# A change to a kernel

A Trainium2 kernel in raw Bass. Each change is traced through the code before it is run; then its result is given, and at the end why.

## The inputs

From the reference program:

~~~python
D_MODEL = 1024
BATCH = 1
SEQ = 512
DEPTH = 1
ATTN_HEADS = 8
HEAD_DIM = 64
ATTN_WIDTH = ATTN_HEADS * HEAD_DIM
CONV_GROUPS = 8
CONV_CH = D_MODEL - ATTN_WIDTH
MIX_WIDTH = ATTN_WIDTH + CONV_CH
IN_COLS = 3 * ATTN_WIDTH + 2 * CONV_CH
CONV_KERNEL = 31
MOBA_BLOCK = 256
MOBA_TOPK = 3
Q_CHUNK = 128
NUM_BUCKETS = 32
MAX_DISTANCE = 128
D_FF = -(-8 * D_MODEL // (3 * 256)) * 256
RMS_EPS = 1e-6
LN_EPS = 1e-5
NEG_INF = -1e30
ATTN_SCALE = HEAD_DIM ** -0.5
DEPTH_2 = 2
ROT_DIM = HEAD_DIM // 4
ROPE_THETA = 500000.0
Q_BLOCK = 128
EPS = 1e-6
FOX_HEADS = D_MODEL // (2 * HEAD_DIM)
FOX_WIDTH = FOX_HEADS * HEAD_DIM
FOX_FGATE_BIAS = 3.0
DIFF_V_DIM = 2 * HEAD_DIM
DIFF_HEADS = D_MODEL // (2 * DIFF_V_DIM)
DIFF_WIDTH = DIFF_HEADS * DIFF_V_DIM
DSA_HEADS = D_MODEL // (2 * HEAD_DIM)
DSA_NOPE = HEAD_DIM - ROT_DIM
DSA_WIDTH = DSA_HEADS * HEAD_DIM
DSA_KV_RANK = 128
IDX_HEADS = 4
IDX_DIM = 64
IDX_TOPK_MAX = 256
SB_HEADS = D_MODEL // (2 * HEAD_DIM)
D_FF_2 = 2816
def setup_inputs(seed=0):
    out = dict(first_inputs(seed))
    for name, value in second_inputs(seed + 1).items():
        if name != "x":
            out[name + "_2"] = value
    return out
def setup_inputs(seed=0):
    import zlib
    import numpy as np
    out = dict(_drawn_inputs(seed))
    spreads = {}
    factors = {'mix_norm_g': 3.44,
     'conv_ln_g': 2.782,
     'ffn_norm_g': 3.068,
     'ffn_norm_2': 2.965,
     'final_norm_2': 8.077,
     'ev_fgate_b_2': 26.624,
     'ev_subln_2': 4.281,
     'od_kv_norm_2': 8.0,
     'ffn_conv_b_2': 2.908}
    for name, (base, spread) in spreads.items():
        noise = np.random.default_rng([zlib.crc32(name.encode()), seed]).standard_normal(out[name].shape)
        drawn = base * np.exp(spread * noise) if base else spread * noise
        out[name] = __import__('jax').numpy.asarray(drawn.astype(out[name].dtype))
    for name, factor in factors.items():
        out[name] = (out[name] * factor).astype(out[name].dtype)
    return out
~~~

## The kernel

This version passes the check below. Parts that the changes do not touch are left out, as marked.

~~~python
from contextlib import ExitStack
import math
import numpy as np
import concourse.bass as bass
from concourse import mybir
F32 = mybir.dt.float32
F32R = mybir.dt.float32r
BF16 = mybir.dt.bfloat16
I32 = mybir.dt.int32
ALU = mybir.AluOpType
ACT = mybir.ActivationFunctionType
AX = mybir.AxisListType
P = 128
S = 512
D = 1024
DC = D // P
HD = 64
# ... lines 18 to 21 left out
TAPS = 31
PADL = TAPS - 1
# ... lines 24 to 27 left out
SCALE = HD ** -0.5
# ... lines 29 to 35 left out
PHASES = [("in1", 10), ("out1", 4), ("up1", FC), ("down1", 12),
          ("in2", 13), ("out2", 4), ("up2", FC), ("down2", 12),
          ("in3", 11), ("out3", 4), ("up3", FC), ("down3", 12)]
BASE, PAIR = {}, {}
_n = _o = 0
for _name, _k in PHASES:
    BASE[_name], PAIR[_name] = _n, _o
# ... lines 43 to 48 left out
for _name, _k in [("gain", 8 * DC), ("conv_w", 4 * TAPS), ("conv_b", 4), ("ln_g", 4), ("ln_b", 4),
# ... lines 50 to 55 left out
FILLS = [("norm0", 8, 8), ("att1", 8, 4), ("norm1", 8, 8), ("norm3", 8, 8), ("att2", 8, 4),
# ... lines 57 to 68 left out
UPDATE = {"out1": 0, "down1": 1, "norm2": 2, "out2": 3, "down2": 4, "out3": 5, "down3": 6, "norm7": 7}
QKV = {"in1": 0, "in2": 6, "in3": 19}
def bank_free():
    free = {}
    for name, k in PHASES:
        for j in range(4 if name.startswith("down") else k):
            o = PAIR[name] + j
            if name in ("out1", "out2", "out3", "down1", "down2", "down3"):
                free[o] = ("x", DC * UPDATE[name] + 2 * j + 2)
            elif name == "in1":
                free[o] = ("glu", j + 1) if j < 4 else ("qkv", j - 3)
            elif name in ("in2", "in3"):
                free[o] = ("qkv", QKV[name] + j + 1)
# ... lines 82 to 87 left out
def plan_units():
    units, n, m, k = {1: [], 2: [], 3: []}, 0, 0, 0
    for group, (t, kind, p) in enumerate((t, kind, p) for t, kind in KINDS for p in range(4)):
        m = 0 if p == 0 else m
        for qt in range(QT):
            u = Unit()
            u.t, u.kind, u.p, u.qt, u.w = t, kind, p, qt, P * (qt + 1)
            u.n, u.m, u.group, u.first, u.last = n, m, group, qt == 0, qt == QT - 1
            n, m, k = n + 1, m + 1, k + (kind != "sb")
# ... lines 97 to 99 left out
KINDS = ((1, "moba"), (2, "diff"), (2, "fox"), (3, "sb"), (3, "dsa"))
UNITS = plan_units()
AHEAD = 3
def filler_steps():
    plan, step = {}, 0
    for i in range(-AHEAD, 24):
        count = 2 if i < 21 or i == 23 else 3
        plan[i] = [(6 + (step + k) // 8, (step + k) % 8) for k in range(count)]
        step += count
# ... lines 109 to 115 stand in the diff
    return [UNITS[t][i:i + 16] for i in range(0, len(UNITS[t]), 16)]
SEMS = (
    "consts", "add0", "pos_in", "bias_in", "rows_out", "bias_out", "fg_out", "nc_in",
    "whi", "wlo", "slab",
# ... lines 120 to 123 left out
    "pad", "glu_g", "glu", "taps", "ln_sum", "ln_act", "ln_dve", "brow_mm", "brow_ev", "masks",
    "rope_dve", "rope_act",
    "qkv", "rot", "rope_t", "rope_c", "rope", "fg_ev", "fg_act", "fg_dve", "cq_mm", "cq_ev", "age", "dec",
# ... lines 127 to 132 left out
def build(nc, weights, vectors, x_in, positions, bias_rows, buckets, uk, uv,
          squares, ramp, out):
    ctx = ExitStack()
    decay_dram = nc.dram_tensor("decay_rows_scratch", (HEADS, S), F32, kind="Internal").ap()
    rows_dram = nc.dram_tensor("bias_rows_scratch", (HEADS, 640), F32, kind="Internal").ap()
    with ctx:
# ... lines 139 to 166 left out
        ring1, pT1, qk1, v1, bias_t, cu, cacc, brow, bb, oh = area(
            *[(n + "1", s, d) for n, s, d in common],
            ("qk1", [P, 8, S], F32), ("v1", [P, QT, 512], F32), ("bias_t", [P, HEADS, S], F32),
# ... lines 170 to 184 left out
        QK = {1: qk1, 2: qk2, 3: qk3}
        V = {1: v1, 2: v2, 3: v3}
        ps = ctx.enter_context(nc.psum_tensor("ps", [P, 8, 512], F32))
        BX, BT, BO = 3, 4, 6
        KEYS = (1, 2, 3, 0)
        LOGIT_BANK, LOGIT_TILE = (7, 4, 5, 6), (0, 1, 2, 4)
        def lane_rows(lane):
            return slice(HD * lane, HD * lane + HD)
# ... lines 193 to 205 stand in the diff
        landed = [ctx.enter_context(nc.semaphore(f"s_landed{j}")) for j in range(2)]
        s_x = [ctx.enter_context(nc.semaphore(f"s_x_in{c}")) for c in range(DC)]
        s_out = ctx.enter_context(nc.semaphore("s_out"))
# ... lines 209 to 228 left out
        def _(pool):
            def wait(name, value):
                pool.wait_ge(sem[name], value)
# ... lines 232 to 250 left out
            for c in range(1, 6):
                for squares_in, first, total, name in (("sq", 0, 3, "acc2"), ("sq3", 2, 5, "acc3")):
# ... lines 253 to 255 left out
                    step = 2 if name == "acc3" else 1
                    nc.gpsimd.tensor_tensor(tmp[:, total, :], tmp[:, first if c == 1 else total, :],
                                            tmp[:, first + step * (c % 2), :], ALU.add).then_inc(sem[name], 1)
# ... lines 259 to 266 left out
            for u in runs_of(2)[1]:
# ... lines 268 to 280 left out
            wait("slab", BASE["in3"])
# ... lines 282 to 285 left out
        def _(pe):
            def wait(name, value):
                pe.wait_ge(sem[name], value)
# ... lines 289 to 292 left out
            def feature_major(slot, bank, hi, lo, k0, nk, start, stop, fill=None, halves=(0, 1), at=0):
                for k in range(nk):
                    if fill is not None:
                        fill(k0 + k)
                    for half in halves:
                        c = (at + k) * 256 + half * P
                        wh, wl = w_hi[:, slot, c:c + P], w_lo[:, slot, c:c + P]
                        dst = ps[:, bank + half, :]
                        pe.matmul(dst, wh, hi[:, k0 + k, :], start=start and k == 0, stop=False)
                        pe.matmul(dst, wh, lo[:, k0 + k, :], start=False, stop=False)
                        last = pe.matmul(dst, wl, hi[:, k0 + k, :], start=False,
                                         stop=stop and k == nk - 1)
                return last
            def token_major(slot, bank):
                for t in range(QT):
                    dst = ps[:, bank + t // 2, (t % 2) * 256:(t % 2) * 256 + 256]
                    for k in range(DC):
# ... lines 310 to 313 left out
                        last = pe.matmul(dst, al, w_hi[:, slot, c:c + 256], start=False, stop=k == DC - 1)
                return last
            def in_fill(name):
                return lambda k: wait("alo", LOWS[name] + k + 1)
            def project(name, j, fill=None, halves=(0, 1), tokens=False):
                n, o = BASE[name] + j, PAIR[name] + j
                slab_waits(n, o)
                bank = 2 * (o % 2)
                if tokens:
                    last = token_major(n % 2, bank)
                else:
                    last = feature_major(n % 2, bank, a_hi, a_lo, 0, DC, True, True, fill, halves)
                last.then_inc(sem["slab"], 1)
# ... lines 327 to 329 left out
            def last_out(name):
                n, o = BASE[name] + 3, PAIR[name] + 3
                slab_waits(n, o)
                for k in range(DC):
                    last = feature_major(n % 2, 2 * (o % 2), a_hi, a_lo, k, 1, k == 0, k == DC - 1, at=k)
                    last.then_inc(sem["afree" if k < DC - 1 else "slab"], 1)
# ... lines 336 to 339 left out
            def out_half(name, j, k0, fill=lambda k: None):
                n, o = BASE[name] + j, PAIR[name] + j
                if k0 == 0:
                    slab_waits(n, o)
                for k in range(k0, k0 + 4):
                    fill(k)
                    for half in range(2):
# ... lines 347 to 351 left out
                        last = pe.matmul(dst, wl, a_hi[:, k, :], start=False, stop=k == DC - 1)
                if k0:
                    last.then_inc(sem["slab"], 1)
            def out_proj(name, fill):
                wait("oev", UNITS[int(fill[-1])][-1].group + 1)
                wait("alo", LOWS[fill] + (4 if fill != "att3" else 0))
                for j in range(3):
                    project(name, j)
                last_out(name)
            def ffn_up(name, norm, k):
                project(name, 0, in_fill(norm))
                late_sum(k)
                project(name, 1)
                free, value = BANK_FREE[PAIR[name]]
                with pe.Fori(0, FC // 2 - 1) as i:
                    for j in range(2):
                        n = BASE[name] + 2 + j
# ... lines 369 to 371 left out
                        feature_major(n % 2, 2 * (o % 2), a_hi, a_lo, 0, DC, True, True
                                      ).then_inc(sem["slab"], 1)
# ... lines 374 to 377 left out
            def ffn_down(name, f, k):
                for p in range(4):
                    k0 = 0
                    for t, nk in enumerate(DOWN_K):
                        n = BASE[name] + 3 * p + t
# ... lines 383 to 387 left out
                        feature_major(n % 2, 2 * (o % 2), h_hi, h_lo, k0, nk, t == 0, t == 2,
                                      fill).then_inc(sem["slab"], 1)
# ... lines 390 to 396 left out
            def rotate(t, r, chunk):
                if r >= 2:
                    wait("rope_t", r - 1)
                pe.matmul(ps[:, BT + r % 2, :], rotm, QK[t][:, chunk, :], start=True,
# ... lines 401 to 407 stand in the diff
                if u.kind == "diff" and u.first:
# ... lines 409 to 414 stand in the diff
                    f = lane_rows(lane)
                    if u.kind == "dsa":
                        qq, kk = qk3[f, 4 + u.p, q], qk3[f, KEYS[u.p], 0:u.w]
                    else:
                        c = 8 if u.kind in ("diff", "sb") else 0
                        qq, kk = QK[u.t][f, c + u.p, q], QK[u.t][f, c + 4 + u.p, 0:u.w]
                    m = pe.matmul(lane_scores(u, lane), qq, kk, start=True, stop=u.kind != "sb")
                    if u.kind != "sb":
                        m.then_inc(sem["sc"], 1)
                if u.kind == "sb":
# ... lines 425 to 427 left out
            def turn(u):
                for lane in lanes_of(u):
                    diff = u.kind == "diff"
                    wait("pr", 2 * u.n + (2 if diff else lane + 1))
                    if u.n >= 1:
                        wait("pt", 2 * (u.n - 1) + (2 if diff else lane + 1))
                    if u.kind == "fox" and u.m == 3 and lane:
# ... lines 435 to 438 left out
                    m.then_inc(sem["tr"], 2 if diff else 1)
            def values(u):
# ... lines 441 to 446 stand in the diff
                if u.kind == "diff" and u.m == 0:
                    wait("rtok", 1)
                    wait("cq_ev", 1)
                q = slice(u.qt * P, (u.qt + 1) * P)
                for b in range(u.qt + 1):
                    for lane in lanes_of(u):
                        h = 2 * u.p + lane
                        p = PT[u.t][:, (2 * u.n + lane) % 4, b * P:(b + 1) * P]
                        if u.kind == "diff":
                            vv, dst = v2[:, b, 512 + u.p * P:512 + (u.p + 1) * P], ps[:, BO + u.group % 2, q]
                        else:
                            vv = (v4 if u.kind == "dsa" else V[u.t])[:, b, h * HD:(h + 1) * HD]
# ... lines 459 to 470 left out
            def expand_keys(p):
                if p < 2:
                    wait("v_ev", p + 3)
                else:
# ... lines 475 to 486 stand in the diff
                    for k in range(step % 2 * 4, step % 2 * 4 + 4):
                        c = k * 256
                        ah, al = a_hi[:, k, t * P:(t + 1) * P], a_lo[:, k, t * P:(t + 1) * P]
                        pe.matmul(dst, ah, w_hi[:, n % 2, c:c + 256], start=k == 0, stop=False)
                        pe.matmul(dst, ah, w_lo[:, n % 2, c:c + 256], start=False, stop=False)
                        last = pe.matmul(dst, al, w_hi[:, n % 2, c:c + 256], start=False, stop=k == DC - 1)
                if step == 7:
                    last.then_inc(sem["slab"], 1)
            def attend(run, steps={}):
                n, kind = len(run), run[0].kind
                for i in range(-AHEAD, n + 4):
# ... lines 498 to 504 stand in the diff
                        values(run[i - 1])
                    if 0 <= i - 3 < n and run[i - 3].last and run[i - 3].kind == "diff":
                        h = run[i - 3].p
                        wait("df_sq", h + 1)
                        if i < n and run[i].kind != "diff":
                            wait("pt", 2 * run[i].n + 2)
                        if h:
                            wait("df_ln", h)
                        pe.matmul(ps[:, BT + 1, :], ones, tmp[:, 0, :], start=True, stop=True
                                  ).then_inc(sem["df_sum"], 1)
# ... lines 515 to 529 stand in the diff
                          ).then_inc(sem["ln_sum"], 1)
            wait("oev", UNITS[1][-1].group + 1)
            out_half("out1", 0, 0)
# ... lines 533 to 536 left out
            out_half("out1", 1, 0)
            for j in range(2):
                out_half("out1", j, 4, lambda k: wait("alo", LOWS["att1"] + k - 3))
            project("out1", 2)
            last_out("out1")
# ... lines 542 to 546 left out
            project("in2", 0, in_fill("norm3"), halves=(0,))
# ... lines 548 to 551 left out
            for bank, tiles in ((BT, (3, 0, 1)), (BT + 1, (5, 2, 4))):
                for k, part in enumerate(tiles):
                    pe.matmul(ps[:, bank, :], ones, tmp[:, part, :], start=k == 0, stop=k == 2
                              ).then_inc(sem["sums"], 1)
            for j in range(1, 6):
                project("in2", j, tokens=j >= 5)
# ... lines 558 to 566 left out
                if j >= 2:
                    for r in (2 * (j - 2), 2 * (j - 2) + 1):
                        wait("qkv", QKV["in2"] + j)
                        rotate(2, r, 8 + r)
            attend(UNITS[2], STEPS)
            out_proj("out2", "att2")
# ... lines 573 to 578 left out
            def index_logits(b):
                for h in range(IDXH):
# ... lines 581 to 583 left out
                    elif h == IDXH - 1:
# ... lines 585 to 588 left out
            project("in3", 0, in_fill("norm5"))
            late_sum(5)
            project("in3", 1)
            wait("rstd", ROOT[5])
            token_rows(tmp[:, 5, :])
            wait("qkv", QKV["in3"] + 1)
# ... lines 595 to 599 left out
            project("in3", 2, halves=(0,))
            wait("qkv", QKV["in3"] + 2)
            rotate(3, 10, 2)
            rotate(3, 11, 3)
            project("in3", 3)
# ... lines 605 to 608 left out
            project("in3", 4)
            index_logits(2)
            project("in3", 5)
            index_logits(1)
            project("in3", 6)
# ... lines 614 to 618 left out
            project("in3", 7)
# ... lines 620 to 623 left out
            project("in3", 8)
            expand_keys(0)
            expand_keys(1)
            project("in3", 9, tokens=True)
# ... lines 628 to 630 left out
            wait("qkv", QKV["in3"] + 11)
# ... lines 632 to 638 left out
        def _(act):
            A = nc.scalar
            def wait(name, value):
                act.wait_ge(sem[name], value)
            def split(n):
                if n >= NSLAB:
                    return
                act.wait_ge(landed[n % 2], 16 * (n // 2 + 1))
                if n >= 2:
                    wait("slab", n - 1)
                A.copy(w_hi[:, n % 2, :], raw[:, n % 2, :]).then_inc(sem["whi"], 1)
# ... lines 650 to 661 left out
            def root(k):
# ... lines 663 to 666 left out
                A.activation(tmp[:, 5, :], tmp[:, 4, :], ACT.Exp, scale=-0.5).then_inc(sem["rstd"], 1)
            def parts(name):
                for c in range(DC):
                    wait("u", c + 1)
                    A.copy(a_hi[:, c, :], tmp[:, 2 + c % 2, :]).then_inc(sem["ahi"], 1)
# ... lines 672 to 680 left out
            def high(name, k, c):
                if k in AFREE and c < DC - 1:
                    wait("afree", 7 * AFREE[k] + c + 1)
                elif k in AFREE:
                    wait("slab", BASE[name] + 4)
# ... lines 686 to 688 left out
            def late_down(name, k):
# ... lines 690 to 692 left out
                for p in range(4):
                    split(BASE[name] + 3 * p + 2)
                    split(BASE[name] + 3 * p + 3)
# ... lines 696 to 702 left out
                    split(BASE[name] + 3 * p + 4)
            def squares_twice(c):
# ... lines 705 to 708 left out
                A.activation(tmp[:, 2 + 2 * (c % 2), :], xT[:, c, :], ACT.Square, scale=col("gain", DC * 2 + c)
                             ).then_inc(sem["sq3"], 1)
            def roots_twice():
                wait("sums", SUMS[2])
                A.activation(tmp[:, 4, :], ps[:, BT, :], ACT.Ln, bias=col("eps"), scale=1.0 / D
                             ).then_inc(sem["r23_act"], 1)
                wait("r23_act", 1)
                A.activation(tmp[:, 0, :], tmp[:, 4, :], ACT.Exp, scale=-0.5).then_inc(sem["r23_act"], 1)
                A.activation(tmp[:, 1, :], tmp[:, 4, :], ACT.Exp, scale=-1.0).then_inc(sem["r23_act"], 1)
                wait("r23_dve", 1)
                A.activation(tmp[:, 4, :], tmp[:, 2, :], ACT.Ln, bias=col("eps"), scale=1.0 / D
                             ).then_inc(sem["r23_act"], 1)
                wait("r23_act", 4)
                A.activation(tmp[:, 1, :], tmp[:, 4, :], ACT.Exp, scale=-0.5).then_inc(sem["r23_act"], 1)
            def late_phase(name, k):
                act.preload_act_table_set("natural_log_exp_and_others")
                for p in range(3):
                    squares_of(k, 2 * p)
                    squares_of(k, 2 * p + 1)
                    split(BASE[name] + p + 2)
# ... lines 729 to 732 left out
                split(BASE[name] + 5)
                root(k)
            def ffn_first():
                with act.Fori(0, FC // 2) as i:
                    act.preload_act_table_set("silu_and_others")
                    for j in range(2):
                        n = BASE["up1"] + j
                        act.wait_ge(sem["slab"], i * 2 + (n + 1))
                        act.wait_ge(landed[n % 2], i * 16 + 16 * ((n + 2) // 2 + 1))
                        A.copy(w_hi[:, n % 2, :], raw[:, n % 2, :]).then_inc(sem["whi"], 1)
# ... lines 743 to 745 left out
                        A.copy(h_hi[:, i * 2 + j, :], tmp[:, 3 + j, :]).then_inc(sem["hhi"], 1)
            def ffn_conv(name, f):
                cols = COL["ffn2" if f == 1 else "ffn3"]
                with act.Fori(0, FC // 2) as i:
                    act.preload_act_table_set("silu_and_others")
                    for j in range(2):
                        n, before = BASE[name] + j, FC * (f - 1) + j
                        act.wait_ge(sem["slab"], i * 2 + (n + 1))
                        act.wait_ge(landed[n % 2], i * 16 + 16 * ((n + 2) // 2 + 1))
                        A.copy(w_hi[:, n % 2, :], raw[:, n % 2, :]).then_inc(sem["whi"], 1)
                        for g in (1, 0):
# ... lines 757 to 764 left out
                            A.activation(tmp[:, 3 + j if g else 2, :], tmp[:, g, :], ACT.Identity,
                                         bias=b, scale=w).then_inc(sem["lin"], 1)
# ... lines 767 to 769 left out
                        A.copy(h_hi[:, i * 2 + j, :], tmp[:, 3 + j, :]).then_inc(sem["hhi"], 1)
            def exps(u):
                for lane in range(2):
# ... lines 773 to 775 left out
                    A.activation(e, e, ACT.Exp, bias=stat[:, slot, 0:1], scale=-1.0,
                                 accum_out=stat[:, slot, 1:2]).then_inc(sem["ex"], 1)
            def sticks(u):
                for lane in range(2):
# ... lines 780 to 782 left out
                    A.activation(tmp[:, (2 * u.m + lane) % 6, 0:u.w], lane_scores(u, lane), ACT.Sigmoid, scale=-1.0
# ... lines 784 to 788 left out
            def move(u):
                if u.n >= 2:
                    wait("pv", u.n - 1)
                for lane in lanes_of(u):
                    diff = u.kind == "diff"
# ... lines 794 to 799 stand in the diff
                n, kind = len(run), run[0].kind
                ends = {i: u for i, u in enumerate(run) if u.last}
                for i in range(-AHEAD, n + 6):
                    a = i + AHEAD
                    if a < n:
                        if run[a].kind == "sb":
                            sticks(run[a])
                        else:
                            if run[a] is runs_of(3)[1][0]:
                                act.preload_act_table_set("natural_log_exp_and_others")
                            exps(run[a])
                    norms = {k: ends[i - k] for k in (2, 4) if i - k in ends and ends[i - k].kind == "diff"}
                    if 4 in norms:
                        u = norms[4]
                        wait("df_sum", u.p + 1)
                        A.activation(tmp[:, 0, :], ps[:, BT + 1, :], ACT.Ln, bias=col("eps"),
# ... lines 816 to 827 stand in the diff
                        u = norms[2]
                        wait("pv", u.n + 1)
                        if u.p:
                            wait("oev", u.group)
                        A.activation(tmp[:, 0, :], ps[:, BO + u.group % 2, :], ACT.Square
                                     ).then_inc(sem["df_sq"], 1)
                    if 4 in norms:
# ... lines 835 to 841 stand in the diff
            for c in range(1, DC, 2):
                act.dma_start(xT[:, c, :], x_in[c]).then_inc(s_x[c], 16)
# ... lines 844 to 847 left out
            split(0)
            root(0)
            parts("norm0")
            split(1)
            wait("rope_dve", 7)
            A.activation(sinT[:, :], cosT[:, :], ACT.Sin).then_inc(sem["rope_act"], 1)
            A.activation(tmp[:, 1, :], cosT[:, :], ACT.Abs).then_inc(sem["rope_act"], 1)
# ... lines 855 to 861 stand in the diff
                    if j == 0:
                        wait("rope_act", 3)
                    else:
                        wait("glu", j)
# ... lines 866 to 881 stand in the diff
            wait("ln_sum", 8)
            A.activation(tmp[:, 4, :], ps[:, BT + 1, :], ACT.Ln, bias=col("ln_eps"), scale=1.0 / 512
                         ).then_inc(sem["ln_act"], 1)
            wait("ln_act", 5)
            A.activation(tmp[:, 5, :], tmp[:, 4, :], ACT.Exp, scale=-0.5).then_inc(sem["ln_act"], 1)
            for c in range(4):
                wait("ln_dve", 5 + c)
                A.activation(tmp[:, c, :], cacc[:, c, :], ACT.Silu, bias=col("ln_b", c),
                             scale=col("ln_g", c)).then_inc(sem["ln_act"], 1)
                wait("ln_act", 7 + c)
                A.copy(a_hi[:, 4 + c, :], tmp[:, c, :]).then_inc(sem["ahi"], 1)
            late_phase("out1", 1)
# ... lines 894 to 898 left out
            for j in range(6):
                split(BASE["in2"] + j + 2)
                if j == 0:
# ... lines 902 to 904 left out
                    A.activation(fg[:, 1, :], fg[:, 1, :], ACT.Exp, scale=-1.0).then_inc(sem["fg_act"], 1)
# ... lines 906 to 908 left out
            attend(UNITS[2], FILLED)
            late_phase("out2", 4)
# ... lines 911 to 913 left out
            for j in range(11):
                split(BASE["in3"] + j + 2)
                if j == 2:
                    wait("qkv", QKV["in3"] + 3)
                    A.activation(tmp[:, 2, :], ckv[:, :], ACT.Square).then_inc(sem["kv_sq"], 1)
                if j == 3:
                    wait("kv_sum", 1)
                    A.activation(tmp[:, 4, :], ps[:, 6, :], ACT.Ln, bias=col("eps"), scale=1.0 / RANK
                                 ).then_inc(sem["kv_root"], 1)
                    wait("kv_root", 1)
                    A.activation(tmp[:, 3, :], tmp[:, 4, :], ACT.Exp, scale=-0.5).then_inc(sem["kv_root"], 1)
                if 3 <= j < 6:
                    b = 6 - j
                    for h in range(IDXH):
# ... lines 928 to 931 left out
                        elif h == IDXH - 1:
# ... lines 933 to 935 left out
                if j in (6, 7):
                    for t in (2 * j - 12, 2 * j - 11):
                        wait("v_mm", t + 1)
                        A.copy(v4[:, t, :], ps[:, 6 + t % 2, :]).then_inc(sem["v_ev"], 1)
            attend(UNITS[3])
# ... lines 941 to 945 left out
        def _(dve):
            Vv = nc.vector
            def wait(name, value):
                dve.wait_ge(sem[name], value)
            def split(n):
                if n >= NSLAB:
                    return
                wait("whi", n + 1)
                Vv.tensor_tensor(w_lo[:, n % 2, :], raw[:, n % 2, :], w_hi[:, n % 2, :].bitcast(F32),
                                 ALU.subtract).then_inc(sem["wlo"], 1)
# ... lines 956 to 959 left out
            def normed(k, name):
                split(0)
# ... lines 962 to 977 left out
            def out_phase(name):
                per = 3 if name.startswith("down") else 1
                for p in range(4):
                    for t in range(per):
                        n = BASE[name] + per * p + t
                        if t == per - 1:
                            wait("slab", n + 1)
                            bank = 2 * ((PAIR[name] + p) % 2)
# ... lines 986 to 996 left out
            def add_x(name, p):
                wait("slab", BASE[name] + p + 1)
# ... lines 999 to 1013 left out
            def late_down(name, norm, k):
                for p in range(4):
                    split(BASE[name] + 3 * p + 2)
                    split(BASE[name] + 3 * p + 3)
                    wait("slab", BASE[name] + 3 * p + 3)
# ... lines 1019 to 1034 left out
            def ffn_first():
                with dve.Fori(0, FC // 2) as i:
                    for j in range(2):
                        n, o = BASE["up1"] + j, PAIR["up1"] + j
                        dve.wait_ge(sem["slab"], i * 2 + (n + 1))
# ... lines 1040 to 1055 left out
            def ffn_conv(name, f):
                cols = COL["ffn2" if f == 1 else "ffn3"]
                with dve.Fori(0, FC // 2) as i:
                    for j in range(2):
                        n, o = BASE[name] + j, PAIR[name] + j
                        before = FC * (f - 1) + j
                        dve.wait_ge(sem["slab"], i * 2 + (n + 1))
# ... lines 1063 to 1068 left out
                        for tap in (1, 0):
                            for g in (1, 0):
# ... lines 1071 to 1077 left out
                                step = Vv.scalar_tensor_tensor(out=to, in0=tmp[:, g, 0:S - lag], scalar=w, in1=to,
                                                               op0=ALU.mult, op1=ALU.add)
                                if tap == 1:
                                    step.then_inc(sem["fstep"], 1)
                        step.then_inc(sem["fconv"], 1)
# ... lines 1083 to 1087 left out
            for lo, hi, n in ((0, 1, 9), (0, 2, 9), (0, 3, 9), (0, 4, 4 * TAPS - 27)):
# ... lines 1089 to 1093 left out
            def taps(count):
                for _ in range(count):
                    k = done_taps[0]
                    if k == 4 * TAPS:
                        return
                    c, j = tap_order[k]
                    src = cu[:, c, j:j + S]
                    if j == 0:
                        wait("glu", c + 1)
                        Vv.tensor_scalar(cacc[:, c, :], src, col("conv_w", c * TAPS), col("conv_b", c),
                                         ALU.mult, ALU.add).then_inc(sem["taps"], 1)
                    else:
                        wait("taps", latest[c])
                        Vv.scalar_tensor_tensor(out=cacc[:, c, :], in0=src, scalar=col("conv_w", c * TAPS + j),
                                                in1=cacc[:, c, :], op0=ALU.mult, op1=ALU.add
                                                ).then_inc(sem["taps"], 1)
                    done_taps[0] += 1
                    latest[c] = k + 1
            def move_features(name, j, dst, scale, halves=2, pair=None):
                n, o = BASE[name] + j, PAIR[name] + j
                wait("slab", n + 1)
                bank = 2 * (o % 2 if pair is None else pair)
                rows = (r23[:, :] if name == "in2" else tmp[:, 5, :]).unsqueeze(1).to_broadcast([P, halves, S])
                Vv.scalar_tensor_tensor(out=dst, in0=ps[:, bank:bank + halves, :], scalar=scale, in1=rows,
                                        op0=ALU.mult, op1=ALU.mult).then_inc(sem["qkv"], 1)
            def move_tokens(name, j, v, c0, pair=None):
                n, o = BASE[name] + j, PAIR[name] + j
                wait("slab", n + 1)
                bank = 2 * (o % 2 if pair is None else pair)
                Vv.tensor_tensor(v[:, :, c0:c0 + 256], ps[:, bank:bank + 2, :].rearrange(
                    "p b (t c) -> p (b t) c", c=256), small[:, 8:12].unsqueeze(2).to_broadcast([P, QT, 256]),
                    ALU.mult).then_inc(sem["qkv"], 1)
# ... lines 1126 to 1134 left out
            def taken(u):
                if u.n >= 4:
                    wait("tr", 2 * (u.n - 4) + 2)
                for lane in range(2):
# ... lines 1139 to 1142 left out
                    if u.kind == "moba":
                        mask = bias_t[:, h, 0:u.w][:, ::-1]
                    elif u.kind == "fox":
                        wait("dec", u.m + 1)
                        mask = tmp[:, 2 + (2 * u.m + lane) % 4, 0:u.w]
                    elif u.kind == "diff":
# ... lines 1149 to 1152 left out
                    Vv.tensor_tensor_reduce(out=dst, in0=src, in1=mask, scale=-1.0, scalar=3e38, op0=ALU.add,
# ... lines 1154 to 1165 left out
            def factors(u):
# ... lines 1167 to 1170 left out
                if u.kind != "diff":
# ... lines 1172 to 1177 left out
                                 ).then_inc(sem["df_e2"], 1)
                wait("df_e2", u.m + 1)
                Vv.scalar_tensor_tensor(out=e, in0=e, scalar=stat[:, a, 2:3], in1=e2, op0=ALU.mult,
# ... lines 1181 to 1187 stand in the diff
                    move_features("in2", j, qk2[:, c:c + 2, :], SCALE if c < 4 else 1.0, pair=1)
                split(BASE["in2"] + j + 2)
            def attend(run, spare=lambda: None, filled={}):
                n, kind = len(run), run[0].kind
                ends = {i: u for i, u in enumerate(run) if u.last}
                name = f"att{run[0].t}"
                for i in range(-AHEAD, n + 6):
                    a = i + AHEAD
                    if a < n and run[a].kind != "sb":
                        if run[a] is runs_of(3)[1][0]:
                            latent_masks()
                        taken(run[a])
                    if 0 <= a - 1 < n:
                        if run[a - 1].kind == "sb":
                            sb_left(run[a - 1])
                        else:
# ... lines 1204 to 1213 stand in the diff
                        Vv.tensor_tensor(a_lo[:, c, :], ps[:, BO + u.group % 2, :],
                                         a_hi[:, c, :].bitcast(F32), ALU.subtract).then_inc(sem["oev"], 1)
                    if i - 5 in ends and ends[i - 5].kind == "diff":
                        u = ends[i - 5]
                        wait("df_root", u.p + 1)
# ... lines 1219 to 1225 stand in the diff
            for c in range(1, DC):
                wait("sq", c + 1)
# ... lines 1228 to 1248 left out
            normed(0, "norm0")
            split(1)
# ... lines 1251 to 1255 left out
            for part, value in enumerate(TWO_PI):
                rope_step(Vv.scalar_tensor_tensor(out=ang, in0=turns, scalar=-value, in1=ang,
                                                  op0=ALU.mult, op1=ALU.add))
                wait("rope_dve", 4 + part)
# ... lines 1260 to 1266 stand in the diff
                    Vv.tensor_tensor(cu[:, j, PADL:PADL + S], ps[:, 2 * (o % 2), :], tmp[:, 0, :], ALU.mult
                                     ).then_inc(sem["glu"], 1)
                    taps(0 if j == 0 else 2)
                else:
                    taps(3)
                split(BASE["in1"] + j + 2)
                if j == 0:
                    wait("brow_mm", 1)
                    Vv.tensor_copy(brow[:, 0:512], ps[0:HEADS, 6, :]).then_inc(sem["brow_ev"], 1)
                    Vv.tensor_copy(brow[:, 512:640], ps[0:HEADS, 7, 0:P]).then_inc(sem["brow_ev"], 1)
# ... lines 1277 to 1283 stand in the diff
                Vv.scalar_tensor_tensor(out=cacc[:, c, :], in0=ps[:, BT, :], scalar=-1.0 / 512,
                                        in1=cacc[:, c, :], op0=ALU.mult, op1=ALU.add).then_inc(sem["ln_dve"], 1)
# ... lines 1286 to 1291 left out
            late_phase("out1", "norm1", 1)
# ... lines 1293 to 1306 left out
            for j in range(6):
                n, o = BASE["in2"] + j, PAIR["in2"] + j
                if j == 0:
                    wait("slab", n + 1)
                    wait("r23_dve", 2)
                    Vv.tensor_tensor(fg[:, 0, :], ps[0:HEADS, 2 * (o % 2), :], r23[0:HEADS, :], ALU.mult
                                     ).then_inc(sem["qkv"], 1)
                    wait("qkv", QKV["in2"] + 1)
# ... lines 1315 to 1318 left out
                elif j < 5:
                    move_features("in2", j, qk2[:, 2 * j + 6:2 * j + 8, :], SCALE if j < 3 else 1.0)
                else:
                    move_tokens("in2", j, v2, 512 + 256 * (j - 5))
                split(n + 2)
# ... lines 1324 to 1345 left out
            attend(UNITS[2], filled=FILLED)
            late_phase("out2", "norm4", 4)
# ... lines 1348 to 1390 left out
            for j in range(11):
                if j == 0:
                    move_features("in3", 0, qk3[:, 0:2, :], 1.0)
                elif j == 1:
                    move_features("in3", 1, qk3[:, 2:4, :], 1.0)
                elif j == 2:
                    move_features("in3", 2, ckv[:, :].unsqueeze(1), 1.0, halves=1)
                elif j < 9:
                    move_features("in3", j, qk3[:, 2 * (j - 3) + 4:2 * (j - 3) + 6, :],
                                  1.0 if j >= 7 else SCALE)
# ... lines 1401 to 1403 left out
                split(BASE["in3"] + j + 2)
# ... lines 1405 to 1436 left out
            def latent_masks():
                top_rounds(len(rounds))
                wait("taken", 2 * runs_of(3)[0][-1].n + 2)
# ... lines 1440 to 1444 left out
            attend(UNITS[3], lambda: top_rounds(3))
# ... lines 1446 to 1472 left out
def pack_weights(w_in, w_out, w_gate, w_up, w_down, ev_in, ev_out, od_in, od_out, ffn_in, ffn_out):
# ... lines 1474 to 1477 left out
    def down(w):
        for full in slabs(w, every):
            for k0 in (0, 8, 16):
                part = full[:, k0:k0 + 8]
                if part.shape[1] < 8:
# ... lines 1483 to 1489 stand in the diff
    res += slabs(both, halves)
    down(w_down)
# ... lines 1492 to 1505 left out
def pack_vectors(gains, conv_w, conv_b, ln_g, ln_b, ffn_w, ffn_b, subln, kv_norm, fgate_b, lams):
# ... lines 1507 to 1510 left out
    put("conv_w", conv_w.T.reshape(4, P, TAPS).transpose(1, 0, 2).reshape(P, 4 * TAPS))
    for name, a in (("conv_b", conv_b), ("ln_g", ln_g), ("ln_b", ln_b)):
        put(name, a.reshape(4, P).T)
    for layer, name in enumerate(("ffn2", "ffn3")):
# ... lines 1515 to 1527 left out
def kernel(**inputs):
    import concourse.bacc as bacc
    from concourse.bass_utils import run_bass_kernel_spmd
    a = {k: np.asarray(v) for k, v in inputs.items()}
# ... lines 1532 to 1555 left out
    arrays = {k + "_dram": np.ascontiguousarray(v) for k, v in arrays.items()}
    args = [nc.dram_tensor(k, v.shape, mybir.dt.from_np(v.dtype), kind="ExternalInput").ap()
            for k, v in arrays.items()]
    out = nc.dram_tensor("out_dram", (DC, P, S), F32, kind="ExternalOutput").ap()
# ... lines 1560 to 1562 left out
~~~

## The check

Each version is built for the chip and then run in the instruction-level simulator with its race detector on. The run must end, and the outputs must be finite and agree with the reference within bounds. A version can fail by a data race, a semaphore race, a deadlock, NaN or inf, wrong values, a read of memory that it has not written, or a refusal by the build. The simulator fills memory that was never written with NaN and refuses most reads of bytes that still belong to an earlier tile.

## Change 1, to the kernel above

~~~diff
--- before.py
+++ after.py
@@ -109,7 +109,10 @@
     return plan
 STEPS = filler_steps()
 FILLED = {i: steps[-1][0] for i, steps in STEPS.items() if steps[-1][1] == 7}
-TOKENS = (5, 6, 9, 12)
+TOKENS = {"in1": (6, 9), "in2": (5, 6, 9, 12)}
+STEPS1 = {i: [(7 + k // 8, k % 8) for k in (2 * (i + AHEAD), 2 * (i + AHEAD) + 1)] for i in range(-AHEAD, 9)}
+FILLED1 = {i: steps[-1][0] for i, steps in STEPS1.items() if steps[-1][1] == 7}
+ALONE1 = 10 + AHEAD
 ALONE = 16 + 24 + AHEAD
 LATER = {26: 0, 27: 1, 28: 2, 30: 3}
 def runs_of(t):
@@ -193,13 +196,13 @@
         def lane_ring(u, lane):
             return RING[u.t][:, (2 * u.n + lane) % 8, 0:u.w]
         def lane_scores(u, lane):
-            pair = 0 if u.t == 2 and u.n < ALONE else u.n % 2
+            pair = 0 if shared(u) else u.n % 2
             return ps[:, 2 * pair + lane, 0:u.w]
+        def shared(u):
+            return u.n < {1: ALONE1, 2: ALONE, 3: 0}[u.t]
         def evicted(run, i):
-            late = run[0].t == 2
-            k = 19 if late and i == 24 else -1 if late and i == 21 else i - 2
-            u = run[k] if 0 <= k < len(run) else None
-            return u if u is not None and u.last and u.kind != "diff" else None
+            hold = {1: 9, 2: 24, 3: 0}[run[0].t]
+            return [u for k, u in enumerate(run) if u.last and u.kind != "diff" and max(k + 2, hold) == i]
         def lanes_of(u):
             return (0,) if u.kind == "diff" else (0, 1)
         sem = {name: ctx.enter_context(nc.semaphore("s_" + name)) for name in SEMS}
@@ -401,7 +404,7 @@
                           stop=True).then_inc(sem["rot"], 1)
             def scores(u):
                 q = slice(u.qt * P, (u.qt + 1) * P)
-                if u.t == 2 and 1 <= u.n < ALONE:
+                if u.n >= 1 and shared(u):
                     wait("taken", 2 * u.n)
                 elif u.n >= 2:
                     wait("taken", 2 * (u.n - 1))
@@ -409,6 +412,8 @@
                     wait("rope", 5 + u.p)
                 if u.kind == "fox" and u.first and u.p % 2 == 0:
                     wait("qkv", QKV["in2"] + (9 if u.p == 0 else 12))
+                if u.t == 1 and u.n in (0, 8, ALONE1):
+                    wait("qkv", {0: 3, 8: 5, ALONE1: 6}[u.n])
                 if u.t == 2 and u.n == ALONE:
                     wait("qkv", QKV["in2"] + 13)
                 for lane in range(2):
@@ -441,6 +446,8 @@
                 wait("pt", 2 * u.n + 2)
                 if u.first and u.group >= 2:
                     wait("oev", u.group - 1)
+                if u.t == 1 and u.m == 8:
+                    wait("qkv", 6)
                 if u.t == 2 and u.first and u.p % 2 == 0:
                     j = {"diff": (6, 7), "fox": (10, 13)}[u.kind][u.p // 2]
                     wait("qkv", QKV["in2"] + j)
@@ -475,12 +482,12 @@
                     wait("k_ev", p - 1)
                 pe.matmul(ps[:, 6 + p % 2, :], wuk[:, p, :], ckv[:, :], start=True, stop=True
                           ).then_inc(sem["k_mm"], 1)
-            def filler(j, step):
-                n = BASE["in2"] + j
+            def filler(name, j, step):
+                n = BASE[name] + j
                 if step == 0:
                     wait("wlo", n + 1)
-                    wait("qkv", QKV["in2"] + j)
-                if j not in TOKENS:
+                    wait("qkv", QKV[name] + j - (4 if name == "in1" else 0))
+                if j not in TOKENS[name]:
                     last = feature_major(n % 2, 2, a_hi, a_lo, step, 1, step == 0, step == DC - 1, at=step)
                 else:
                     t, dst = step // 2, ps[:, 2 + step // 4, (step // 2 % 2) * 256:(step // 2 % 2) * 256 + 256]
@@ -498,7 +505,7 @@
                     if i + AHEAD < n:
                         scores(run[i + AHEAD])
                     for j, step in steps.get(i, ()):
-                        filler(j, step)
+                        filler(f"in{run[0].t}", j, step)
                     if 0 <= i < n:
                         turn(run[i])
                     if 1 <= i <= n:
@@ -515,15 +522,14 @@
             pe.wait_ge(sem["consts"], 32)
             wait("add0", DC - 1)
             pe.matmul(ps[:, BT, :], ones, tmp[:, 3, :], start=True, stop=True).then_inc(sem["sums"], 1)
-            for j in range(10):
-                project("in1", j, in_fill("norm0") if j == 0 else None, tokens=j >= 8)
+            for j in range(7):
+                project("in1", j, in_fill("norm0") if j == 0 else None, tokens=j >= 6)
                 if j == 0:
                     pe.wait_ge(sem["bias_in"], 32)
                     pe.matmul(ps[0:HEADS, 6, :], bb[:, :], oh[:, 0:512], start=True, stop=True)
                     pe.matmul(ps[0:HEADS, 7, 0:P], bb[:, :], oh[:, 512:640], start=True,
                               stop=True).then_inc(sem["brow_mm"], 1)
-            wait("qkv", 6)
-            attend(runs_of(1)[0])
+            attend(UNITS[1], STEPS1)
             wait("taps", 4 * TAPS)
             for c in range(4):
                 pe.matmul(ps[:, BT, :], ones, cacc[:, c, :], start=c == 0, stop=c == 3
@@ -794,6 +800,17 @@
                     wait("tr", 2 * u.n + (2 if diff else lane + 1))
                     A.copy(PT[u.t][:, (2 * u.n + lane) % 4, 0:u.w], ps[:, BT + lane, 0:u.w]
                            ).then_inc(sem["pt"], 2 if diff else 1)
+            def move_first(j, pair):
+                wait("slab", BASE["in1"] + j + 1)
+                bank = ps[:, 2 * pair:2 * pair + 2, :]
+                if j in TOKENS["in1"]:
+                    c = 0 if j == 6 else 256
+                    A.copy(v1[:, :, c:c + 256], bank.rearrange("p b (t c) -> p (b t) c", c=256)
+                           ).then_inc(sem["qkv"], 1)
+                else:
+                    c = {4: 0, 5: 4, 7: 2, 8: 6}[j]
+                    A.activation(qk1[:, c:c + 2, :], bank, ACT.Copy, scale=SCALE if c < 4 else 1.0
+                                 ).then_inc(sem["qkv"], 1)
             def out_chunk(u):
                 return (4 if u.kind in ("diff", "sb") else 0) + u.p
             def attend(run, filled={}):
@@ -816,12 +833,13 @@
                                      scale=1.0 / P).then_inc(sem["df_ln"], 1)
                     if 0 <= i < n:
                         move(run[i])
+                    if i in filled and run[0].t == 1:
+                        move_first(filled[i], 1)
                     if i in filled:
-                        split(BASE["in2"] + filled[i] + 2)
-                    u = evicted(run, i)
-                    if u is not None:
-                        if u.kind == "fox" and u.p == 0:
-                            wait("slab", BASE["in2"] + 13)
+                        split(BASE[f"in{run[0].t}"] + filled[i] + 2)
+                    for u in evicted(run, i):
+                        if u.p == 0 and u.kind in ("moba", "fox"):
+                            wait("slab", BASE["out1"] if u.t == 1 else BASE["out2"])
                         wait("pv", u.n + 1)
                         A.copy(a_hi[:, out_chunk(u), :], ps[:, BO + u.group % 2, :]).then_inc(sem["ahi"], 1)
                     if 2 in norms:
@@ -835,7 +853,7 @@
                         u = norms[4]
                         wait("df_ln", u.p + 1)
                         A.activation(tmp[:, 0, :], tmp[:, 0, :], ACT.Exp, scale=-0.5).then_inc(sem["df_root"], 1)
-                    if filled and i in LATER:
+                    if run[0].t == 2 and i in LATER:
                         u = ends[4 * LATER[i] + 3]
                         wait("oev", u.group + 1)
                         A.copy(a_hi[:, 4 + u.p, :], qk2[:, 8 + u.p, :]).then_inc(sem["ahi"], 1)
@@ -855,7 +873,7 @@
             wait("rope_act", 2)
             A.activation(cosT[:, :], tmp[:, 1, :], ACT.Sin, bias=col("half_pi"), scale=-1.0
                          ).then_inc(sem["rope_act"], 1)
-            for j in range(10):
+            for j in range(7):
                 n, o = BASE["in1"] + j, PAIR["in1"] + j
                 if j < 4:
                     wait("slab", n + 1)
@@ -866,16 +884,9 @@
                     A.activation(tmp[:, 0, :], ps[:, 2 * (o % 2) + 1, :], ACT.Sigmoid).then_inc(sem["glu_g"], 1)
                 split(n + 2)
                 if j >= 4:
-                    wait("slab", n + 1)
-                    bank = ps[:, 2 * (o % 2):2 * (o % 2) + 2, :]
-                    if j < 8:
-                        A.activation(qk1[:, 2 * (j - 4):2 * (j - 4) + 2, :], bank, ACT.Copy,
-                                     scale=SCALE if j < 6 else 1.0).then_inc(sem["qkv"], 1)
-                    else:
-                        A.copy(v1[:, :, 256 * (j - 8):256 * (j - 7)], bank.rearrange(
-                            "p b (t c) -> p (b t) c", c=256)).then_inc(sem["qkv"], 1)
+                    move_first(j, o % 2)
             act.preload_act_table_set("natural_log_exp_and_others")
-            attend(runs_of(1)[0])
+            attend(UNITS[1], FILLED1)
             for c in range(4):
                 wait("ln_dve", c + 1)
                 A.activation(tmp[:, c, :], cacc[:, c, :], ACT.Square).then_inc(sem["ln_act"], 1)
@@ -1181,7 +1192,7 @@
                                         op1=ALU.add).then_inc(sem["pr"], 2)
             fills = {"att1": 0, "att2": 0, "att3": 0}
             def filled_slab(j):
-                if j in TOKENS:
+                if j in TOKENS["in2"]:
                     move_tokens("in2", j, v2, {6: 768, 9: 0, 12: 256}[j], pair=1)
                 else:
                     c = {7: 0, 8: 4, 10: 2, 11: 6}[j]
@@ -1204,10 +1215,11 @@
                             factors(run[a - 1])
                     if 0 <= i < n:
                         spare()
-                    if i in filled:
+                    if i in filled and run[0].t == 2:
                         filled_slab(filled[i])
-                    u = evicted(run, i)
-                    if u is not None:
+                    elif i in filled:
+                        split(BASE["in1"] + filled[i] + 2)
+                    for u in evicted(run, i):
                         fills[name] += 1
                         c = (4 if u.kind == "sb" else 0) + u.p
                         wait("ahi", FILL[name] + fills[name])
@@ -1219,7 +1231,7 @@
                         Vv.scalar_tensor_tensor(out=qk2[:, 8 + u.p, :], in0=ps[:, BO + u.group % 2, :],
                                                 scalar=small[:, 6:7], in1=tmp[:, 0, :], op0=ALU.mult,
                                                 op1=ALU.mult).then_inc(sem["oev"], 1)
-                    if filled and i in LATER:
+                    if run[0].t == 2 and i in LATER:
                         u = ends[4 * LATER[i] + 3]
                         fills[name] += 1
                         low(4 + u.p, qk2[:, 8 + u.p, :], FILL[name] + fills[name])
@@ -1260,7 +1272,7 @@
             rope_step(Vv.tensor_scalar(ang, ang, 3.1415925, -3.1415925, ALU.min, ALU.max))
             wait("rope_dve", 7)
             wait("rope_act", 3)
-            for j in range(10):
+            for j in range(7):
                 o = PAIR["in1"] + j
                 if j < 4:
                     wait("glu_g", j + 1)
@@ -1277,7 +1289,8 @@
                 else:
                     taps(7)
             wait("bias_out", 16 * HEADS)
-            attend(runs_of(1)[0], lambda: taps(3))
+            attend(UNITS[1], lambda: taps(4), FILLED1)
+            taps(4 * TAPS)
             wait("taps", 4 * TAPS)
             wait("ln_sum", 4)
             for c in range(4):
@@ -1483,7 +1496,7 @@
                     part = np.concatenate([part, np.zeros((P, 8 - part.shape[1], 256), np.float32)], axis=1)
                 res.append(part)
     res += slabs(w_in, [np.concatenate([r(1536 + P * j, P), r(2048 + P * j, P)]) for j in range(4)]
-                 + [r(256 * j, 256) for j in range(6)])
+                 + [r(256 * j, 256) for j in (0, 2, 4, 1, 3, 5)])
     res += slabs(w_out, every)
     both = np.concatenate([w_gate, w_up], axis=1)
     halves = [np.concatenate([r(P * j, P), r(FF + P * j, P)]) for j in range(FC)]
~~~

### Trace

1. The hunks in order.
 - Constants: `TOKENS` becomes a dict; `STEPS1`, `FILLED1` and `ALONE1 = 13` are added.
 - `lane_scores`, `shared`, `evicted`: the score banks (0–1 or 2–3) and the eviction iterations.
 - `scores`, `values`: new `qkv` waits for t=1.
 - `filler`: takes a name; writes banks 2–3.
 - PE main: `in1` projects 7 slabs, then `attend(UNITS[1], STEPS1)`.
 - Act: `move_first` writes `qk1`/`v1` and increments `qkv`; `attend` moves, splits and evicts a list; the j loop runs to 7.
 - DVE: `attend` splits for t=1, evicts a list, and guards `LATER` by t; the loop runs to 7; `taps(4)`, then `taps(4 * TAPS)`.
 - `pack_weights`: `in1` columns ordered 0,2,4,1,3,5.

2. Data layout. Columns 0–511 are q, 512–1023 k, 1024–1535 v. Slab 4 is q chunks 0–1, 5 is k 0–1, 6 is v 0–255, 7 is q 2–3, 8 is k 2–3, 9 is v 256–511. `c = {4: 0, 5: 4, 7: 2, 8: 6}[j]` and `c = 0 if j == 6 else 256` agree. `SCALE if c < 4` touches only q. `TOKENS["in1"] = (6, 9)` marks exactly the v slabs, and `tokens=j >= 6` covers 6. This closes.

3. Filler schedule. i=-3 gives slab 7 steps 0,1; i=0 gives steps 6,7; i=1 starts slab 8, i=4 ends it; i=5 starts slab 9, i=8 ends it. `FILLED1` is {0:7, 4:8, 8:9}. All 24 steps appear once.

4. PSUM banks 2–3. Can a filler overwrite an unread result? Step 0 waits `QKV[name] + j - 4`: 3, 4 and 5 for slabs 7, 8 and 9. Increments are j=4→1, 5→2, 6→3, 7→4, 8→5, 9→6, all by Act in order. Value 3 covers slab 5, the last user of bank 2; 4 and 5 cover the previous filler. Slab 9 is token-major: tile 0 finishes its eight k (steps 0,1) before tile 1 starts in that bank, so a start flag never clears an open group, the danger the Trainium skill's PSUM page describes. Closed.

5. Score banks. Unit 0 uses banks 0–1, last used by slab 6 (o=6); `{0: 3, ...}` waits for its move. Units 1–12 wait `taken 2*u.n`, so the preceding unit has been consumed. Unit 13 goes to banks 2–3 after `qkv` 6, which is slab 9's move. Unit 14 returns to pair 0 and waits `taken` 26, covering unit 12; unit 15 waits 28, covering unit 13. No overlap.

6. Operands of the second half. Unit 8 (p=2) is the first to read q chunk 2 and k chunk 6; it waits `qkv` 5, which covers slabs 7 and 8. `values` at m=8 waits 6, so `v1[:, :, 256:512]` exists. Values of units 0–7 use heads 0–3, columns 0–255, covered by the earlier wait for 3 on PE. Act writes of chunks 2–3 and 6–7 are disjoint from units 0–7's reads.

7. Weight slots. The seven-trip loop splits through slab 8 (j=6). `split(BASE + filled + 2)` gives 9, 10 and 11 at i=0, 4, 8, after which `late_phase` begins at `BASE[name] + p + 2` = 12. Act's split 9 waits `slab` 8, reached by slab 7 at PE i=0; split 11 waits 10, reached at i=8. Filler 9 at i=5 waits `wlo` 10, supplied by DVE's split 9 at i=0. Count and slots agree.

8. Deadlock around i=0? PE i=0: `scores(3)` waits `taken` 6, DVE's work through i=-1. The fillers finish slab 7, then `turn(0)` waits `pr` from DVE's `factors(run[0])` at i=-2. Act then does `move(0)`, `move_first(7)`, split 9; DVE's split waits for that. PE i=1 waits `taken` 8 (DVE i=0, issued before its split) and `qkv` 4 (Act i=0). Each edge points backward. At i=4, slab 8 ends, Act moves it, and PE i=5 needs `qkv` 5 for both unit 8 and filler 9: again backward.

9. Eviction. Could the early outputs overwrite `a_hi`/`a_lo` while fillers read them? Hold is 9: ends 3 and 7 both go at i=9, 11 at 13, 15 at 17. Act waits `slab` at `BASE["out1"]` = 10 for p=0, so slab 9 has ended; DVE writes `a_lo` only after `ahi`, hence after that. The p=1 eviction follows on the same Act path. `values(8)` at PE i=9 needs bank 6 freed: `oev` 1. Act at i=9 needs `move(9)` first, requiring `turn(9)`, which PE issues before `values(8)`; it then needs `pv` 4 and 8, both from i≤8. Thus no cycle. Group 3 at i=13 needs `oev` 2, also from i=9. `ahi` order is p0, p1, matching `fills` 1, 2.

10. Does t=2 change? `max(k+2, 24)` gives 24 for k=19, then 25, 29, 33: the same as before. `BASE["out2"]` equals `BASE["in2"] + 13`. `shared` keeps `ALONE` 43. For t=3, hold 0 gives k+2. The `LATER` guard on t=2 keeps that branch to t=2. Nothing changes.

11. Taps. j=1–3 give 2+7=9 each, matching the 9,9,9 availability groups. j=4–6 give 10 each: 57. Sixteen spare calls of 4 give 121; `taps(4 * TAPS)` does the last 3 and returns at 124. PE's wait for 124 comes after its attention, on which DVE no longer depends. Closed.

12. Removed waits. PE's `wait("qkv", 6)` is replaced by 3/5/6. `out1` slab 0 (o=10) writes bank 0 after the final `oev`, so every score has been consumed. Chunks 4–7 of `a_hi`, written after the layer norm, follow Act's `slab` 10 wait.

13. Legality. `move_first` is a ScalarE copy from PSUM to SBUF with an immediate scale. The natural-log-exp set is preloaded before the fillers; the Trainium skill's ScalarE page says copy appears in every set. Names and defaults resolve.

14. One thing is not printed: the queue order of the slab and bias DMAs (lines 209 to 250). DVE now waits `bias_out` with only splits through 8 finished. A cycle would need the bias transfer queued behind a slab load of 11 or later; nothing printed suggests it, as `brow_ev` comes at j=0.

15. Weighing. The riskiest access is the early attention output into `a_hi` while `in1` still multiplies; `wait("slab", BASE["out1"] if u.t == 1 ...)` closes it. No printed line yields a fault; the remaining doubt is the unseen DMA order. The forecast is a pass.

Verdict before the run: it passes the check (chance of passing: 86 in 100).

### Result

The version passed the check. It also gave the right result on a Trainium2 chip.

## Why change 1 passed

A near version deadlocked:

~~~text
DeadlockException: Deadlock detected!
simulate(): machine quiescent with 34 timeline(s) still parked — deadlock:
  core 0 I-11120: parked on SemWait { wait: SyncWait { sync_type: semaphore, id: 109, ant_name: Some("s_wlo"), wait_mode: sem_ge_reg, wait_value: None, wait_reg: Some("SP_tmp_67") }, receive_overhead_ns: 0 }
  core 0 I-1225: parked on SemWait { wait: SyncWait { sync_type: semaphore, id: 141, ant_name: Some("s_taps"), wait_mode: sem_ge_imm, wait_value: Some(124), wait_reg: None }, receive_overhead_ns: 29 }
[cut]
~~~

From that version to this one:

~~~diff
--- before.py
+++ after.py
@@ -1291,4 +1291,5 @@
             wait("bias_out", 16 * HEADS)
             attend(UNITS[1], lambda: taps(4), FILLED1)
+            taps(4 * TAPS)
             wait("taps", 4 * TAPS)
             wait("ln_sum", 4)
~~~

The easiest place to break is the convolution tap count on the vector queue. `TAPS = 31` over four chunks makes 124 steps, and each step increments `taps` once.

The projection loop now has seven trips. Trips 1 to 3 issue 2 + 7 taps each, which is 27. Trips 4 to 6 issue 3 + 7 each, which is 30, so 57 in all. `attend` calls `spare()` only under `0 <= i < n`, so sixteen units at `taps(4)` add 64. The total is 121, three short. `taps(4 * TAPS)` after `attend` issues the last three and returns at `k == 4 * TAPS`. The ten-trip loop needed no such line: 27 + 60 + 16 × 3 is 135, which exceeds 124.

The near version lacks only that line, and its message shows a wait on `s_taps` with `wait_value: Some(124)`. Both the tensor and the vector queue print such a wait. The message does not say which owns I-1225. The vector queue is the only incrementer and itself stops at `wait("taps", 4 * TAPS)`, so the count stays at 121. The parked `SP_tmp_67` wait on `s_wlo` is likely the weight loader, starved because later vector splits never run.

The deciding rule comes from the code: a wait needs increments that add up to its value.

The trace in hindsight. Step 11 decided it: 57 + 64 = 121, and the added call supplies three more. The near version's stop at 124 bears out that count. 

Step 15 ranks the early output into `a_hi` as the riskiest access; the near run exposed the tap count instead, though step 11 had already closed that. Step 14 rested on left-out lines about the slab and bias DMA order; the pass settles that no deadlock arises from it in the simulator, and the chip run gave the right result as well.

To carry over. When a change shortens a loop that also carries background work and alters how much each later call does, recount the total against every wait on that work, and look for a call that issues the remainder before the wait.
